# A change to a kernel

A Trainium2 kernel in Tile for eight cores. Each change is traced through the code before it is run; then its result is given, and at the end why.

## The inputs

From the reference program:

~~~python
D_MODEL = 1024
BATCH = 1
SEQ = 1024
DEPTH = 1
MEM_LEN = 256
EXPAND = 2
D_MIX = EXPAND * D_MODEL
GLA_HEADS = 4
GLA_HEAD_K = 128
GLA_HEAD_V = 256
GLA_KEY_WIDTH = GLA_HEADS * GLA_HEAD_K
GLA_VAL_WIDTH = GLA_HEADS * GLA_HEAD_V
GLA_LOWRANK = 16
GLA_GATE_TAU = 16.0
HGRN_HEADS = 4
HGRN_HEAD_DIM = 128
HGRN_WIDTH = HGRN_HEADS * HGRN_HEAD_DIM
LB_FLOOR = 1e-30
XATTN_HEADS = 4
XATTN_HEAD_DIM = 128
XATTN_WIDTH = XATTN_HEADS * XATTN_HEAD_DIM
SPLIT_SIZES = (GLA_KEY_WIDTH, GLA_KEY_WIDTH, GLA_VAL_WIDTH, GLA_LOWRANK,
               HGRN_WIDTH, HGRN_WIDTH, HGRN_WIDTH,
               XATTN_WIDTH,
               D_MIX)
D_IN_PROJ = 6160
CHUNK = 16
NORM_EPS = 1e-6
kernel_name = "hybrid_gla_hgrn2_memxattn_parallel_heads"
_drawn_inputs = setup_float32
def setup_float32(seed: int = 0) -> dict:
    key = jax.random.key(0)
    ks = jax.random.split(key, 14)
    f32 = jnp.float32
    nrm = lambda k, shape, scale: (jax.random.normal(k, shape, f32) * scale).astype(f32)
    return {
        "x": nrm(ks[0], (BATCH, SEQ, D_MODEL), 1.0),
        "mem": nrm(ks[1], (BATCH, MEM_LEN, D_MODEL), 1.0),
        "norm_w": 1.0 + nrm(ks[2], (DEPTH, D_MODEL), 0.1),
        "w_in": nrm(ks[3], (DEPTH, D_MODEL, D_IN_PROJ), D_MODEL ** -0.5),
        "gla_w_gate_up": nrm(ks[4], (DEPTH, GLA_LOWRANK, GLA_KEY_WIDTH), GLA_LOWRANK ** -0.5),
        "gla_b_gate": nrm(ks[5], (DEPTH, GLA_KEY_WIDTH), 0.1),
        "gla_norm_w": 1.0 + nrm(ks[6], (DEPTH, GLA_HEAD_V), 0.1),
        "hgrn_lower_bounds": nrm(ks[7], (DEPTH, HGRN_WIDTH), 0.5),
        "hgrn_norm_w": 1.0 + nrm(ks[8], (DEPTH, HGRN_HEAD_DIM), 0.1),
        "mem_norm_w": 1.0 + nrm(ks[9], (DEPTH, D_MODEL), 0.1),
        "w_mem_kv": nrm(ks[10], (DEPTH, D_MODEL, 2 * XATTN_WIDTH), D_MODEL ** -0.5),
        "xattn_norm_w": 1.0 + nrm(ks[11], (DEPTH, XATTN_HEAD_DIM), 0.1),
        "w_out": nrm(ks[12], (DEPTH, D_MIX, D_MODEL), D_MIX ** -0.5),
        "final_norm_w": 1.0 + nrm(ks[13], (D_MODEL,), 0.1),
    }
def setup_float32(seed=0):
    import zlib
    import numpy as np
    out = dict(_drawn_inputs(seed))
    spreads = {}
    factors = {'gla_b_gate': 3.395}
    for name, (base, spread) in spreads.items():
        noise = np.random.default_rng([zlib.crc32(name.encode()), seed]).standard_normal(out[name].shape)
        drawn = base * np.exp(spread * noise) if base else spread * noise
        out[name] = __import__('jax').numpy.asarray(drawn.astype(out[name].dtype))
    for name, factor in factors.items():
        out[name] = (out[name] * factor).astype(out[name].dtype)
    return out
def setup_inputs():
    return {k: jnp.asarray(v).astype(jnp.bfloat16) for k, v in setup_float32(0).items()}
~~~

## The kernel

This version passes the check below. Parts that the changes do not touch are left out, as marked.

~~~python
import math
import concourse.bass as bass
from concourse import mybir
from concourse.kernels.custom_comms.operand import DstId, remote_transfer
from concourse.libnrt import PhysicalAddress, get_dma_mask_from_physical, logical_to_physical_core_id
BF = mybir.dt.bfloat16
F32 = mybir.dt.float32
AF = mybir.ActivationFunctionType
OP = mybir.AluOpType
EPS = 1e-6
LN_FLOOR = math.log(1e-30)
QSCALE = 128 ** -0.5
BIG = 1e30
SILU_MIN = -40.0
GROUPS = [list(range(8))]
S, D, NK = 1024, 1024, 8
C_GQ, C_GK, C_GV, C_LR, C_HQ, C_HF, C_HI, C_XQ, C_G = 0, 512, 1024, 2048, 2064, 2576, 3088, 3600, 4112
def input_shard_spec():
    return {}
class K:
    def __init__(self, tc, ins, outs):
        self.tc, self.nc, self.ins, self.outs = tc, tc.nc, ins, outs
    def consts(self, pool):
        nc = self.nc
        self.ident = pool.tile([128, 128], BF, name="ident")
        nc.gpsimd.memset(self.ident[:], 0.0)
        nc.gpsimd.affine_select(out=self.ident[:], in_=self.ident[:], pattern=[[-1, 128]], compare_op=OP.not_equal,
                                fill=1.0, base=0, channel_multiplier=1)
        self.eps = pool.tile([128, 1], F32, name="eps")
        nc.gpsimd.memset(self.eps[:], EPS)
        self.lnq = pool.tile([128, 1], F32, name="lnq")
        nc.gpsimd.memset(self.lnq[:], math.log(QSCALE))
        self.ones = pool.tile([128, 128], BF, name="ones")
        nc.gpsimd.memset(self.ones[:], 1.0)
        self.zeros = pool.tile([128, 512], F32, name="zeros")
        nc.gpsimd.memset(self.zeros[:], 0.0)
        self.mask = pool.tile([128, 128], mybir.dt.int16, name="mask")
        nc.gpsimd.memset(self.mask[:], 1)
        nc.gpsimd.affine_select(out=self.mask[:], in_=self.mask[:], pattern=[[1, 128]], compare_op=OP.is_ge,
                                fill=0.0, base=0, channel_multiplier=-1)
    def load_vectors(self, pool, psum, rows, into, at):
        nc = self.nc
        n = rows.shape[0]
        tp = psum.tile([128, 16], BF, name="tp")
        nc.tensor.transpose(tp[:, 0:n], rows[:], self.ident[0:n, 0:n])
        nc.vector.tensor_copy(into[:, at : at + n], tp[:, 0:n])
    def wslice(self, col, n):
        return self.ins["w_in"][0, :, bass.ds(col, n)].rearrange("(k p) c -> p k c", p=128)
    def load_w(self, pool, col, n, name):
        t = pool.tile([128, NK, n], BF, name=name)
        self.nc.sync.dma_start(out=t[:], in_=self.wslice(col, n))
        return t
    def norm_rows(self, x_sb, split, part=None):
        nc, scr = self.nc, self.sx
        junk = scr.tile([128, D], BF, name="junk")[:]
        rs = scr.tile([128, 1], F32, name="rs")[:]
        if split == 2:
            ss = scr.tile([128, 2], F32, name="ss")
            nc.scalar.activation(junk[:, 0:512], x_sb[:, 0:512], AF.Square, accum_out=ss[:, 0:1])
            nc.vector.scalar_tensor_tensor(junk[:, 512:D], x_sb[:, 512:D], 1.0, x_sb[:, 512:D], OP.mult, OP.mult,
                                           accum_out=ss[:, 1:2])
            nc.vector.tensor_tensor(rs, ss[:, 0:1], ss[:, 1:2], OP.add)
        elif split == 1:
            nc.vector.scalar_tensor_tensor(junk, x_sb, 1.0, x_sb, OP.mult, OP.mult, accum_out=rs)
        else:
            nc.scalar.activation(junk, x_sb, AF.Square, accum_out=rs)
        nc.scalar.activation(rs, rs, AF.Ln, bias=self.eps[:], scale=1.0 / D)
        nc.scalar.activation(rs, rs, AF.Exp, scale=-0.5)
        src = x_sb if part is None else part
        h = scr.tile([128, D], BF, name="h_sb", bufs=6)[:, 0 : src.shape[1]]
        nc.vector.tensor_scalar(h, src, rs, None, OP.mult)
        return h
    def transposed(self, psum, h, vec, dst, eng=None):
        nc = self.nc
        for j in range(2):
            tp = psum.tile([128, 4, 128], BF, name="tp")
            for k in range(4):
                nc.tensor.transpose(tp[:, k, :], h[:, (j * 4 + k) * 128 : (j * 4 + k + 1) * 128], self.ident[:])
            nc.vector.tensor_tensor(dst[:, j * 4 : j * 4 + 4, :], tp[:],
                                    vec[:, j * 4 : j * 4 + 4].unsqueeze(2).to_broadcast([128, 4, 128]), OP.mult)
    def x_tile(self, psum, i):
        self.transposed(psum, self.hs[i], self.vecn, self.hT0[:, :, i * 128 : (i + 1) * 128])
    def h_rhs(self, k, half):
        if half == 0:
            return self.hT0[:, k, :].rearrange("p (r s) -> p r s", r=4)
        return self.hT1[:, k // 4 * 4 : k // 4 * 4 + 4, k % 4, :]
    def h_lhsT(self, k, i):
        if i < 4:
            return self.hT0[:, k, i * 128 : (i + 1) * 128]
        return self.hT1[:, k // 4 * 4 + i - 4, k % 4, :]
    def proj(self, psum, w, half, name="pj"):
        nc = self.nc
        p = psum.tile([128, 512], F32, name=name)
        for k in range(NK):
            nc.tensor.matmul(p[:].rearrange("c (r s) -> c r s", r=4), lhsT=w[:, k, :], rhs=self.h_rhs(k, half),
                             start=k == 0, stop=k == NK - 1)
        return p
    def softplus_tail(self, scr, z):
        nc = self.nc
        a = scr.tile([128, 512], F32, name="sp_a")
        nc.scalar.activation(a[:], z, AF.Abs)
        nc.scalar.activation(a[:], a[:], AF.Exp, scale=-1.0)
        l = scr.tile([128, 512], F32, name="sp_l")
        nc.scalar.activation(l[:], a[:], AF.Ln, bias=1.0)
        return l
    def silu(self, one, scr, g, w, name):
        nc = self.nc
        gs = scr.tile([128, 512], BF, name="si_g")
        nc.vector.tensor_scalar(gs[:], g[:], SILU_MIN, None, OP.max)
        e = scr.tile([128, 512], F32, name="si_e")
        nc.scalar.activation(e[:], gs[:], AF.Exp, scale=-1.0)
        nc.scalar.activation(e[:], e[:], AF.Ln, bias=1.0)
        sg = scr.tile([128, 512], BF, name="si_s")
        nc.scalar.activation(sg[:], e[:], AF.Exp, scale=-1.0)
        out = one.tile([128, 512], BF, name=name)
        nc.vector.scalar_tensor_tensor(out[:], gs[:], w, sg[:], OP.mult, OP.mult)
        return out
    def head_out(self, psum, scr, os, sgs, half, blk0, dv):
        nc = self.nc
        ssq = psum.tile([128, 512], F32, name="at")
        for b, o in enumerate(os):
            sq = scr.tile([128, 512], BF, name="ho_sq")
            nc.scalar.activation(sq[:], o[:], AF.Square)
            nc.tensor.matmul(ssq[:], lhsT=self.ones[:], rhs=sq[:], start=b == 0, stop=b == len(os) - 1)
        rs = scr.tile([128, 512], F32, name="ho_rs")
        nc.scalar.activation(rs[:], ssq[:], AF.Ln, bias=self.eps[:], scale=1.0 / dv)
        nc.scalar.activation(rs[:], rs[:], AF.Exp, scale=-0.5)
        for b, (o, sg) in enumerate(zip(os, sgs)):
            t = scr.tile([128, 512], BF, name="ho_t")
            nc.vector.tensor_tensor(t[:], o[:], rs[:], OP.mult)
            nc.vector.tensor_tensor(self.mine[half][:].rearrange("p (h n) b s -> p h n b s", h=2)[:, :, :, blk0 + b, :],
                                    t[:].rearrange("p (n s) -> p n s", n=4).unsqueeze(1).to_broadcast([128, 2, 4, 128]),
                                    sg[:].rearrange("p (n s) -> p n s", n=4).unsqueeze(1).to_broadcast([128, 2, 4, 128]), OP.mult)
    def arms(self):
        for arm in self.tc.SwitchCoreId([mybir.EngineType.Pool], n=128):
            lg = arm.logical
            rank = lg % 8
            node = arm.node_id_4 & 1 if hasattr(arm, "node_id_4") else 0
            phys = [logical_to_physical_core_id(lg - rank + r, node, trn_type="TRN2") for r in range(8)]
            yield rank, lambda to: PhysicalAddress.from_phys(phys[to]), lambda a, to: get_dma_mask_from_physical(phys[a], phys[to])
    def send(self, pa, mask, sem, src, dst):
        self.cc.remote_dma_fused([remote_transfer(dst_ids=[DstId(rid=pa.rid, pnc=pa.pnc)], dma_engine_mask=mask,
                                                  remote_sem=sem.sem, src=src, dst=dst)])
    def send_kv(self):
        for rank, pa, mask in self.arms():
            to = (rank + 4) % 8
            self.send(pa(to), mask(rank, to), self.cc.sems[5], self.kv[:], self.kvr[:])
    def wait_kv(self):
        for rank, pa, mask in self.arms():
            self.cc.wait_inc(self.cc.sems[5], bin(mask((rank + 4) % 8, rank)).count("1"), acquire=[self.kvr[:]])
    def send_mix(self, half):
        sem = self.cc.sems[1 + half]
        self.inc[half] = self.cc.remote_dma_broadcast_einops(
            self.every[half][:], self.mine[half][:].rearrange("p r b s -> p r (b s)"), remote_sem=sem,
            rearrange="R p S f -> S p R f")
def gla_role(kk, head):
    tc, nc, ins = kk.tc, kk.nc, kk.ins
    with tc.sbuf_pool(name="g1", bufs=1) as one, tc.sbuf_pool(name="g2", bufs=2) as two, \
            tc.psum_pool(name="gtp", bufs=2) as ptp, tc.psum_pool(name="gpj", bufs=4) as ppj, \
            tc.psum_pool(name="gat", bufs=2) as pat:
        wv = one.tile([128, NK, 272], BF, name="wv")
        nc.sync.dma_start(out=wv[:, :, 256:272], in_=kk.wslice(C_LR, 16))
        nc.sync.dma_start(out=wv[:, :, 0:256], in_=kk.wslice(C_GV + head * 256, 256))
        wup = one.tile([17, 128], BF, name="wup")
# ... lines 165 to 169 left out
        mss = []
        for i in range(2):
            ms = one.tile([128, D], BF, name=f"ms{i}")
            nc.sync.dma_start(out=ms[:], in_=ins["mem"][0, i * 128 : (i + 1) * 128, :])
            mss.append(ms)
        wmk = one.tile([128, NK, 256], BF, name="wmk")
        for j in range(2):
            nc.sync.dma_start(out=wmk[:, :, j * 128 : j * 128 + 128],
                              in_=ins["w_mem_kv"][0, :, bass.ds(j * 512 + head * 128, 128)].rearrange("(k p) c -> p k c", p=128))
        kk.load_wout()
        mrows = one.tile([8, 128], BF, name="mrows")
        nc.scalar.dma_start(out=mrows[:], in_=ins["mem_norm_w"][0].rearrange("(k p) -> k p", p=128))
        mvec = one.tile([128, 8], F32, name="mvec")
        mT = one.tile([128, NK, 256], BF, name="mT")
        vsb = one.tile([128, 8, 256], BF, name="vsb")
        lrs = one.tile([128, 8, 16], BF, name="lrs")
        lrT = one.tile([17, S], BF, name="lrT")
        nc.gpsimd.memset(lrT[:], 1.0)
        pall = one.tile([128, 9], F32, name="pall")
        nc.vector.memset(pall[:], 0.0)
        cs, eqs, eks, gs, sgs, qts, kts, As, kTs = [], [], [], [], [[], []], [], [], [], []
        rows = one.tile([2, 128], BF, name="vrows")
        nc.scalar.dma_start(out=rows[:], in_=ins["gla_norm_w"][0].rearrange("(k p) -> k p", p=128))
        vec = one.tile([128, 2], F32, name="vec")
        def v_stage(half):
            for i in range(half * 4, half * 4 + 4):
                if i < 3:
                    kk.x_tile(ptp, i + 1)
                pv = ppj.tile([128, 512], F32, name="pj")
                for k in range(NK):
                    nc.tensor.matmul(pv[:, 0:272], lhsT=kk.h_lhsT(k, i), rhs=wv[:, k, :], start=k == 0, stop=k == NK - 1)
                nc.vector.tensor_copy(lrs[:, i, :], pv[:, 256:272])
                nc.scalar.copy(vsb[:, i, :], pv[:, 0:256])
        def memory():
            kk.load_vectors(one, ptp, mrows, mvec, 0)
            for i in range(2):
                kk.transposed(ptp, kk.norm_rows(mss[i][:], 0), mvec, mT[:, :, i * 128 : (i + 1) * 128])
            pm = ppj.tile([128, 512], F32, name="pj")
            for k in range(NK):
                nc.tensor.matmul(pm[:, 0:256], lhsT=wmk[:, k, 0:128], rhs=mT[:, k, :], start=k == 0, stop=k == NK - 1)
            nc.vector.tensor_copy(kk.kv[:, 0:256], pm[:, 0:256])
            pm = ppj.tile([128, 512], F32, name="pj")
            for j in range(2):
                for k in range(NK):
                    nc.tensor.matmul(pm[:, j * 128 : j * 128 + 128], lhsT=mT[:, k, j * 128 : j * 128 + 128],
                                     rhs=wmk[:, k, 128:256], start=k == 0, stop=k == NK - 1)
            nc.scalar.copy(kk.kv[:, 256:512], pm[:, 0:256])
            kk.send_kv()
        def z_stage(half):
            lp = ptp.tile([16, 4, 128], BF, name="tp")
            for n in range(4):
                nc.tensor.transpose(lp[:, n, :], lrs[:, half * 4 + n, :], kk.ident[:])
            nc.vector.tensor_copy(lrT[0:16, half * 512 : half * 512 + 512], lp[:].rearrange("p n s -> p (n s)"))
            z = pat.tile([128, 512], F32, name="at")
            nc.tensor.matmul(z[:], lhsT=wup[:], rhs=lrT[:, half * 512 : half * 512 + 512], start=True, stop=True)
            l = kk.softplus_tail(two, z[:])
            lf = two.tile([128, 512], F32, name="lf")
            nc.vector.scalar_tensor_tensor(lf[:], z[:], 0.0, l[:], OP.min, OP.subtract)
            c = one.tile([128, 4, 128], F32, name=f"c{half}")
            cf = c[:].rearrange("p n s -> p (n s)")
            nc.vector.tensor_tensor_scan(cf, lf[:], kk.zeros[:], 0.0 if half == 0 else cs[0][:, 3, 127:128], OP.add, OP.add)
            cs.append(c)
            d = two.tile([128, 4, 128], F32, name="d")
            nc.vector.tensor_tensor(d[:], c[:], c[:, :, 63:64].to_broadcast([128, 4, 128]), OP.subtract)
            df = d[:].rearrange("p n s -> p (n s)")
            eq = one.tile([128, 512], F32, name=f"eq{half}")
            nc.scalar.activation(eq[:], df, AF.Exp, bias=kk.lnq[:], scale=1.0 / 16)
            ek = one.tile([128, 512], F32, name=f"ek{half}")
            nc.scalar.activation(ek[:], df, AF.Exp, scale=-1.0 / 16)
            nc.vector.tensor_copy(pall[:, 1 + half * 4 : 5 + half * 4], c[:, :, 63])
            g = one.tile([128, 4], F32, name=f"g{half}")
            nc.vector.tensor_tensor(g[:], pall[:, 1 + half * 4 : 5 + half * 4], pall[:, half * 4 : 4 + half * 4], OP.subtract)
            nc.scalar.activation(g[:], g[:], AF.Exp, scale=1.0 / 16)
            eqs.append(eq), eks.append(ek), gs.append(g)
        def gate(half, b):
            gp = kk.proj(ppj, wg[:, :, b * 128 : b * 128 + 128], half)
            sgs[half].append(kk.silu(one, two, gp, vec[:, b : b + 1], f"sg{half}{b}"))
        def qk(half):
            kp = kk.proj(ppj, wk, half)
            kt = one.tile([128, 4, 128], BF, name=f"kt{half}")
            nc.vector.scalar_tensor_tensor(kt[:].rearrange("p n s -> p (n s)"), eks[half][:], BIG, kp[:], OP.min, OP.mult)
            qp = kk.proj(ppj, wq, half)
            qt = one.tile([128, 4, 128], BF, name=f"qt{half}")
            nc.vector.scalar_tensor_tensor(qt[:].rearrange("p n s -> p (n s)"), eqs[half][:], BIG, qp[:], OP.min, OP.mult)
            kts.append(kt), qts.append(qt)
        def scores(half):
            kt, qt = kts[half], qts[half]
            tp = ptp.tile([128, 4, 128], BF, name="tp")
            for n in range(4):
                nc.tensor.transpose(tp[:, n, :], kt[:, n, :], kk.ident[:])
            kT = one.tile([128, 4, 128], BF, name=f"kT{half}")
            nc.scalar.copy(kT[:], tp[:])
            kTs.append(kT)
            at = pat.tile([128, 512], F32, name="at")
            for n in range(4):
                nc.tensor.matmul(at[:, n * 128 : n * 128 + 128], lhsT=kt[:, n, :], rhs=qt[:, n, :], start=True, stop=True)
            a = one.tile([128, 4, 128], BF, name=f"a{half}")
            nc.gpsimd.memset(a[:], 0.0)
            nc.vector.copy_predicated(a[:], kk.mask[:].unsqueeze(1).to_broadcast([128, 4, 128]),
                                      at[:].rearrange("p (n s) -> p n s", n=4))
            As.append(a)
        sbs = [None] * 9
        state = [None]
        def states(half):
            kT = kTs[half]
            for m in range(2):
                kv = ppj.tile([128, 2, 256], F32, name="pj")
                for n in range(2):
                    nc.tensor.matmul(kv[:, n, :], lhsT=kT[:, m * 2 + n, :], rhs=vsb[:, half * 4 + m * 2 + n, :],
                                     start=True, stop=True)
                for n in range(2):
                    ch = half * 4 + m * 2 + n
                    if ch == 7:
                        break
                    g = gs[ch // 4][:, ch % 4 : ch % 4 + 1]
                    u, u2 = state[0], two.tile([128, 256], F32, name="u")
                    if u is None:
                        nc.vector.tensor_copy(u2[:], kv[:, n, :])
                    else:
                        nc.vector.scalar_tensor_tensor(u2[:], u[:], g, kv[:, n, :], OP.mult, OP.add)
                    state[0] = u2
                    if ch % 4 < 3:
                        next_state(ch + 1)
        def next_state(ch):
            sb = one.tile([128, 256], BF, name=f"sb{ch}")
            nc.scalar.activation(sb[:], state[0][:], AF.Copy, scale=gs[ch // 4][:, ch % 4 : ch % 4 + 1])
            sbs[ch] = sb
        def values(half):
            qt, a = qts[half], As[half]
            os = [ppj.tile([128, 512], F32, name="pj") for _ in range(2)]
            for n in range(4):
                ch = half * 4 + n
                for b in range(2):
                    o = os[b][:, n * 128 : n * 128 + 128]
                    nc.tensor.matmul(o, lhsT=vsb[:, ch, b * 128 : b * 128 + 128], rhs=a[:, n, :],
                                     start=True, stop=ch == 0)
                    if ch > 0:
                        nc.tensor.matmul(o, lhsT=sbs[ch][:, b * 128 : b * 128 + 128], rhs=qt[:, n, :], start=False, stop=True)
            kk.head_out(pat, two, os, sgs[half], half, 0, 256)
            kk.send_mix(half)
        with tc.manual_schedule(engines={mybir.EngineType.PE, mybir.EngineType.Activation, mybir.EngineType.DVE}):
            v_stage(0)
        kk.load_vectors(one, ptp, rows, vec, 0)
        z_stage(0)
        gate(0, 0)
        memory()
        gate(0, 1)
        v_stage(1)
        z_stage(1)
        qk(0)
        scores(0)
        states(0)
        gate(1, 0)
        values(0)
        qk(1)
        next_state(4)
        scores(1)
        states(1)
        gate(1, 1)
        values(1)
def hx_role(kk, head):
    tc, nc, ins = kk.tc, kk.nc, kk.ins
    with tc.sbuf_pool(name="h1", bufs=1) as one, tc.sbuf_pool(name="h2", bufs=2) as two, \
            tc.psum_pool(name="htp", bufs=2) as ptp, tc.psum_pool(name="hpj", bufs=4) as ppj, \
            tc.psum_pool(name="hat", bufs=2) as pat:
        whi = kk.load_w(one, C_HI + head * 128, 128, "whi")
        whf = kk.load_w(one, C_HF + head * 128, 128, "whf")
        whq = kk.load_w(one, C_HQ + head * 128, 128, "whq")
        wxq = kk.load_w(one, C_XQ + head * 128, 128, "wxq")
        whg = kk.load_w(one, C_G + 1024 + head * 128, 128, "whg")
        wxg = kk.load_w(one, C_G + 1536 + head * 128, 128, "wxg")
        kk.load_wout()
        rows = one.tile([2, 128], BF, name="vrows")
        for name, at, n in (("hgrn_norm_w", 0, 1), ("xattn_norm_w", 1, 1)):
            nc.scalar.dma_start(out=rows[at : at + n, :], in_=ins[name][0].rearrange("(k p) -> k p", p=128))
        vec = one.tile([128, 2], F32, name="vec")
        mkT = kk.kvr[:, 0:256]
        mv = kk.kvr[:, 256:512].rearrange("p (j v) -> p j v", j=2)
        vsb = one.tile([128, 8, 128], BF, name="vsb")
        pall = one.tile([128, 33], F32, name="pall")
        nc.vector.memset(pall[:], 0.0)
        kis = []
        for I in (1, 2):
            t = one.tile([128, 4, 4, 32], BF, name=f"ki{I}")
            nc.gpsimd.memset(t[:], 0.0)
            kis.append(t)
        c = one.tile([128, 1 + S], F32, name="c")
        nc.vector.memset(c[:, 0:1], 0.0)
        st, sgh, sgx, pTs = [], [], [], []
        def v_stage(half):
            pv = ppj.tile([128, 512], F32, name="pj")
            for n in range(4):
                if half == 0 and n < 3:
                    kk.x_tile(ptp, n + 1)
                for k in range(NK):
                    nc.tensor.matmul(pv[:, n * 128 : n * 128 + 128], lhsT=kk.h_lhsT(k, half * 4 + n), rhs=whi[:, k, :],
                                     start=k == 0, stop=k == NK - 1)
            nc.scalar.copy(vsb[:, half * 4 : half * 4 + 4, :], pv[:].rearrange("p (n v) -> p n v", n=4))
        def z_stage(half):
            zp = kk.proj(ppj, whf, half)
            z = two.tile([128, 512], F32, name="z")
            nc.vector.tensor_scalar(z[:], zp[:], LN_FLOOR, None, OP.max)
            l = kk.softplus_tail(two, z[:])
            lf = two.tile([128, 512], F32, name="lf")
            nc.vector.scalar_tensor_tensor(lf[:], z[:], 0.0, l[:], OP.min, OP.subtract)
            c0 = half * 512
            cf = c[:, 1 + c0 : 513 + c0]
            nc.vector.tensor_tensor_scan(cf, lf[:], kk.zeros[:], c[:, c0 : c0 + 1], OP.add, OP.add)
            c3 = cf.rearrange("p (n s) -> p n s", n=16)
            pv = pall[:, 1 + half * 16 : 17 + half * 16]
            nc.vector.tensor_copy(pv, c3[:, :, 15])
            pb = c3[:, :, 15:16].to_broadcast([128, 16, 32])
            d = two.tile([128, 16, 32], F32, name="d")
            nc.vector.tensor_tensor(d[:], c3, pb, OP.subtract)
            eq = one.tile([128, 512], F32, name=f"eq{half}")
            nc.scalar.activation(eq[:], d[:].rearrange("p n s -> p (n s)"), AF.Exp)
            nc.gpsimd.tensor_tensor(z[:], z[:], c[:, c0 : c0 + 512], OP.add)
            du = two.tile([128, 16, 32], F32, name="du")
            nc.vector.tensor_tensor(du[:], z[:].rearrange("p (n s) -> p n s", n=16), pb, OP.subtract)
            kt = one.tile([128, 4, 4, 32], BF, name=f"kt{half}")
            ktf = kt[:].rearrange("p n j s -> p (n j s)")
            nc.scalar.activation(ktf, du[:].rearrange("p n s -> p (n s)"), AF.Exp, scale=-1.0)
            nc.vector.tensor_scalar(ktf, ktf, BIG, None, OP.min)
            F = one.tile([128, 4, 3, 4], F32, name=f"F{half}")
            p4 = pv.rearrange("p (n j) -> p n j", n=4)
            nc.gpsimd.tensor_tensor(F[:], p4[:, :, 1:4].unsqueeze(3).to_broadcast([128, 4, 3, 4]),
                                    p4.unsqueeze(2).to_broadcast([128, 4, 3, 4]), OP.subtract)
            Ff = F[:].rearrange("p n i j -> p (n i j)")
            nc.gpsimd.tensor_scalar(Ff, Ff, 0.0, None, OP.min)
            nc.scalar.activation(Ff, Ff, AF.Exp)
            fq = one.tile([128, 4, 4], F32, name=f"fq{half}")
            prev = pall[:, half * 16 : half * 16 + 16].rearrange("p (n j) -> p n j", n=4)[:, :, 0:1]
            nc.vector.tensor_tensor(fq[:], p4, prev.to_broadcast([128, 4, 4]), OP.subtract)
            nc.scalar.activation(fq[:], fq[:], AF.Exp)
            st.append((kt, eq, F, fq))
        def x_scores(half):
            qp = kk.proj(ppj, wxq, half)
            xq = two.tile([128, 512], BF, name="xq")
            nc.scalar.copy(xq[:], qp[:])
            mx = two.tile([128, 4], F32, name="mx")
            sm = two.tile([128, 4], F32, name="sm")
            pr = two.tile([128, 4, 256], BF, name="pr")
            for m in range(2):
                sc = pat.tile([128, 2, 256], F32, name="at")
                for n in range(2):
                    nn = m * 2 + n
                    nc.tensor.matmul(sc[:, n, :], lhsT=xq[:, nn * 128 : nn * 128 + 128], rhs=mkT, start=True, stop=True)
                mm = mx[:, m * 2 : m * 2 + 2]
                nc.vector.tensor_reduce(mm, sc[:], mybir.AxisListType.X, OP.max)
                nc.vector.tensor_scalar(mm, mm, -QSCALE, None, OP.mult)
                for n in range(2):
                    nn = m * 2 + n
                    nc.scalar.activation(pr[:, nn, :], sc[:, n, :], AF.Exp, bias=mx[:, nn : nn + 1], scale=QSCALE,
                                         accum_out=sm[:, nn : nn + 1])
            nc.vector.reciprocal(sm[:], sm[:])
            for n in range(4):
                nc.vector.tensor_scalar(pr[:, n, :], pr[:, n, :], sm[:, n : n + 1], None, OP.mult)
            return pr
        def x_values(half, pr):
            pT = two.tile([128, 2, 4, 128], BF, name="pT")
            for j in range(2):
                tp = ptp.tile([128, 4, 128], BF, name="tp")
                for n in range(4):
                    nc.tensor.transpose(tp[:, n, :], pr[:, n, j * 128 : j * 128 + 128], kk.ident[:])
                nc.scalar.copy(pT[:, j], tp[:])
            o = ppj.tile([128, 512], F32, name="pj")
            for j in range(2):
                nc.tensor.matmul(o[:], lhsT=mv[:, j, :], rhs=pT[:, j].rearrange("p n s -> p (n s)"), start=j == 0, stop=j == 1)
            kk.head_out(pat, two, [o], [sgx[half]], half, 1, 128)
        state = [None]
        def hq_stage(half):
            kt, eq, F, fq = st[half]
            qp = kk.proj(ppj, whq, half)
            qt = two.tile([128, 4, 4, 32], BF, name="qt")
            nc.vector.scalar_tensor_tensor(qt[:].rearrange("p n j s -> p (n j s)"), eq[:], BIG, qp[:], OP.min, OP.mult)
            qs = two.tile([128, 4, 4, 32], BF, name="qs")
            nc.vector.tensor_tensor(qs[:].rearrange("p n j s -> p (n j) s"), qt[:].rearrange("p n j s -> p (n j) s"),
                                    fq[:].rearrange("p n j -> p (n j)").unsqueeze(2).to_broadcast([128, 16, 32]), OP.mult)
            return qt, qs
        ubs = [None] * 9
        def next_state(ch):
            ub = one.tile([128, 128], BF, name=f"ub{ch}")
            nc.scalar.copy(ub[:], state[0][:])
            ubs[ch] = ub
        def hgrn_scores(half, qt):
            kt, eq, F, fq = st[half]
            k3 = two.tile([128, 4, 4, 32], BF, name="k3")
# ... lines 457 to 461 left out
            tp = ptp.tile([128, 4, 128], BF, name="tp")
            for n in range(4):
                nc.tensor.transpose(tp[:, n, :], k3[:, n].rearrange("p j s -> p (j s)"), kk.ident[:])
            kT = two.tile([128, 4, 128], BF, name="kT")
            nc.scalar.copy(kT[:], tp[:])
            at = pat.tile([128, 512], F32, name="at")
# ... lines 468 to 471 left out
            a = one.tile([128, 4, 128], BF, name=f"a{half}")
# ... lines 473 to 475 left out
            kv = ppj.tile([128, 4, 128], F32, name="pj")
            for n in range(4):
                nc.tensor.matmul(kv[:, n, :], lhsT=kT[:, n, :], rhs=vsb[:, half * 4 + n, :], start=True, stop=True)
            for n in range(4):
# ... lines 480 to 482 left out
                u, u2 = state[0], two.tile([128, 128], F32, name="u")
# ... lines 484 to 490 left out
        def hgrn_values(half, a, qs):
            o = ppj.tile([128, 512], F32, name="pj")
            for n in range(4):
                ch = half * 4 + n
                on = o[:, n * 128 : n * 128 + 128]
                nc.tensor.matmul(on, lhsT=vsb[:, ch, :], rhs=a[:, n, :], start=True, stop=ch == 0)
                if ch > 0:
                    nc.tensor.matmul(on, lhsT=ubs[ch][:], rhs=qs[:, n].rearrange("p j s -> p (j s)"), start=False, stop=True)
            kk.head_out(pat, two, [o], [sgh[half]], half, 0, 128)
        def gates(w, col, half, name, into):
            into.append(kk.silu(one, two, kk.proj(ppj, w, half), vec[:, col : col + 1], name))
        with tc.manual_schedule(engines={mybir.EngineType.PE, mybir.EngineType.Activation, mybir.EngineType.DVE}):
            v_stage(0)
        kk.load_vectors(one, ptp, rows, vec, 0)
        kk.wait_kv()
        z_stage(0)
        z_stage(1)
        qt, qs = hq_stage(0)
        v_stage(1)
        a = hgrn_scores(0, qt)
        gates(whg, 0, 0, "hsg0", sgh)
        hgrn_values(0, a, qs)
        pr = x_scores(0)
        gates(wxg, 1, 0, "xsg0", sgx)
        x_values(0, pr)
        kk.send_mix(0)
        pr = x_scores(1)
        qt, qs = hq_stage(1)
        a = hgrn_scores(1, qt)
        gates(wxg, 1, 1, "xsg1", sgx)
        x_values(1, pr)
        gates(whg, 0, 1, "hsg1", sgh)
        hgrn_values(1, a, qs)
        kk.send_mix(1)
def kernel(tc, ins, outs):
    nc = tc.nc
    kk = K(tc, ins, outs)
    with tc.sbuf_pool(name="base", bufs=1) as base, tc.sbuf_pool(name="sx", bufs=2) as kk.sx:
        kk.xt = [base.tile([128, D], BF, name=f"xt{i}") for i in range(4)]
        for i in range(4):
            nc.sync.dma_start(out=kk.xt[i][:], in_=ins["x"][0, i * 128 : (i + 1) * 128, :])
        nc.scalar.preload_act_table_set("natural_log_exp_and_others")
        vrows = base.tile([8, 128], BF, name="nrows")
# ... lines 534 to 538 left out
        xi = base.tile([128, D], BF, name="xi")
        nc.sync.dma_start(out=xi[:], in_=ins["x"][0, bass.ds(head * 128 + 512, 128), :])
        xh = base.tile([128, 512], BF, name="xh")
        nc.sync.dma_start(out=xh[:], in_=ins["x"][0, bass.ds(head * 128 + 512, 128), bass.ds(cb, 512)])
        hrows = base.tile([4, 128], BF, name="hrows")
        nc.sync.dma_start(out=hrows[:], in_=ins["norm_w"][0, bass.ds(cb, 512)].rearrange("(k p) -> k p", p=128))
        kk.hT0 = base.tile([128, NK, 512], BF, name="hT0")
        kk.hT1 = base.tile([128, 8, 4, 128], BF, name="hT1")
        kk.mine = [base.tile([128, 8, 2, 128], BF, name=f"mine{j}") for j in range(2)]
        kk.every = [base.tile([128, 8, 256], BF, name=f"every{j}") for j in range(2)]
        kk.kv = base.tile([128, 512], BF, name="kv")
        kk.kvr = base.tile([128, 512], BF, name="kvr")
        kk.vecn = base.tile([128, 8], F32, name="vecn")
        kk.inc = [0, 0]
        own = base.tile([128, 4, 128], BF, name="own")
        vech = base.tile([128, 4], F32, name="vech")
        wo = base.tile([128, 8, 2, 512], BF, name="wo")
        xo = [base.tile([128, 512], BF, name=f"xo{j}") for j in range(2)]
        fw = base.tile([128, 512], BF, name="fw")
        yb = [base.tile([128, 514], BF, name=f"yb{j}") for j in range(2)]
        gath = [base.tile([128, 8, 514], BF, name=f"gath{j}") for j in range(2)]
        def load_wout():
            w = ins["w_out"][0]
            nc.gpsimd.tensor_copy(wo[0:1, :, :, 0:1], kk.hT1[0:1, :, 0:2, 0:1])
            for b in range(2):
                nc.sync.dma_start(out=wo[:, 0:4, b, :], in_=w[0:1024, bass.ds(cb, 512)].rearrange("(r b p) d -> p b r d", b=2, p=128)[:, b])
            for b in range(2):
                nc.sync.dma_start(out=wo[:, 4:8, b, :],
                                  in_=w[1024 + b * 512 : 1536 + b * 512, bass.ds(cb, 512)].rearrange("(r p) d -> p r d", p=128))
            for j in range(2):
                nc.sync.dma_start(out=xo[j][:], in_=ins["x"][0, bass.ds((pid % 4) * 128 + j * 512, 128), bass.ds(cb, 512)])
            nc.sync.dma_start(out=fw[:], in_=ins["final_norm_w"][bass.ds(cb, 512)].unsqueeze(0).to_broadcast([128, 512]))
        kk.load_wout = load_wout
        def gather(cc, j):
            sem = cc.sems[3 + j]
            for rank, pa, mask in kk.arms():
                kk.send(pa(0), mask(rank, 0), sem, yb[j][:], gath[j][:, rank, :])
                if rank == 0:
                    cc.wait_inc(sem, sum(bin(mask(r, 0)).count("1") for r in range(8)), acquire=[gath[j][:]])
        def finish_rows(fo, j):
            g = gath[j]
            fin = fo.tile([128, 4, D], BF, name="fin")
            sv = fo.tile([128, 8], F32, name="sv")
            nc.vector.tensor_tensor(sv[:], g[:, :, 512], g[:, :, 513], OP.add)
            rs = fo.tile([128, 4], F32, name="rs")
# ... lines 584 to 586 left out
            for t in range(4):
# ... lines 588 to 591 left out
                else:
                    nc.scalar.activation(dst, src, AF.Copy, scale=rs[:, t : t + 1])
            for t in range(2):
                (nc.sync, nc.scalar)[t].dma_start(out=outs[0][0, j * 512 + t * 256 : j * 512 + t * 256 + 256].rearrange("(t p) d -> p t d", p=128),
                                                  in_=fin[:, t * 2 : t * 2 + 2, :])
        with tc.collective(replica_groups=GROUPS, shared_outs=[kk.hT1[:], kk.kvr[:]] + [t[:] for t in kk.every] + [t[:] for t in gath],
                           sems=6) as kk.cc:
            cc = kk.cc
            with tc.psum_pool(name="px", bufs=2) as px:
                kk.load_vectors(base, px, vrows, kk.vecn, 0)
                kk.hs = [kk.norm_rows(kk.xt[0][:], 2), kk.norm_rows(kk.xt[1][:], 0)]
                h = kk.norm_rows(xi[:], 0, xh[:])
                kk.x_tile(px, 0)
                kk.load_vectors(base, px, hrows, vech, 0)
                kk.hs += [kk.norm_rows(kk.xt[i][:], 0) for i in (2, 3)]
                tp = px.tile([128, 4, 128], BF, name="tp")
                for k in range(4):
                    nc.tensor.transpose(tp[:, k, :], h[:, k * 128 : (k + 1) * 128], kk.ident[:])
                nc.vector.tensor_tensor(own[:], tp[:], vech[:].unsqueeze(2).to_broadcast([128, 4, 128]), OP.mult)
            inc = cc.remote_dma_broadcast_einops(kk.hT1[:].rearrange("p r k s -> p r (k s)"), own[:].rearrange("p k s -> p (k s)"),
                                                 remote_sem=cc.sems[0], repeat="R p f -> S p R f")
            cc.wait_inc(cc.sems[0], inc, acquire=[kk.hT1[:]])
            with tc.If(pid < 4) as cmp:
                gla_role(kk, head)
            with cmp.Else():
                hx_role(kk, head)
            for j in range(2):
                cc.wait_inc(cc.sems[1 + j], kk.inc[j], acquire=[kk.every[j][:]])
            with tc.psum_pool(name="po", bufs=2) as po, tc.sbuf_pool(name="fo", bufs=2) as fo:
                ps = []
                for j in range(2):
                    p = po.tile([128, 512], F32, name="po")
# ... lines 624 to 628 left out
                for j in range(2):
                    y = fo.tile([128, 512], F32, name="y")
                    nc.vector.tensor_tensor(y[:], ps[j][:], xo[j][:], OP.add)
                    junk = fo.tile([128, 512], BF, name="junk")
                    ss = fo.tile([128, 1], F32, name="ss")
# ... lines 634 to 641 left out
~~~

## The check

Each version is built for the chip and then run in the instruction-level simulator with its race detector on. The run must end, and the outputs must be finite and agree with the reference within bounds. A version can fail by a data race, a semaphore race, a deadlock, NaN or inf, wrong values, a read of memory that it has not written, or a refusal by the build. The simulator fills memory that was never written with NaN and refuses most reads of bytes that still belong to an earlier tile. Tile gives a tile its slot at its first write; tiles of one tag take their slots in the order in which the code first writes them, while other ready work may be reordered; a deadlock over slots is found when the kernel is built.

## Change 1, to the kernel above

~~~diff
--- before.py
+++ after.py
@@ -28,6 +28,8 @@
                                 fill=1.0, base=0, channel_multiplier=1)
         self.eps = pool.tile([128, 1], F32, name="eps")
         nc.gpsimd.memset(self.eps[:], EPS)
+        self.shift = pool.tile([128, 1], F32, name="shift")
+        nc.gpsimd.memset(self.shift[:], -SILU_MIN)
         self.lnq = pool.tile([128, 1], F32, name="lnq")
         nc.gpsimd.memset(self.lnq[:], math.log(QSCALE))
         self.ones = pool.tile([128, 128], BF, name="ones")
@@ -70,16 +72,20 @@
         h = scr.tile([128, D], BF, name="h_sb", bufs=6)[:, 0 : src.shape[1]]
         nc.vector.tensor_scalar(h, src, rs, None, OP.mult)
         return h
-    def transposed(self, psum, h, vec, dst, eng=None):
+    def transposed(self, psum, h, vec, dst, act=False):
         nc = self.nc
         for j in range(2):
             tp = psum.tile([128, 4, 128], BF, name="tp")
             for k in range(4):
                 nc.tensor.transpose(tp[:, k, :], h[:, (j * 4 + k) * 128 : (j * 4 + k + 1) * 128], self.ident[:])
+            if j == 1 and act:
+                for k in range(4):
+                    nc.scalar.activation(dst[:, 4 + k, :], tp[:, k, :], AF.Copy, scale=vec[:, 4 + k : 5 + k])
+                continue
             nc.vector.tensor_tensor(dst[:, j * 4 : j * 4 + 4, :], tp[:],
                                     vec[:, j * 4 : j * 4 + 4].unsqueeze(2).to_broadcast([128, 4, 128]), OP.mult)
     def x_tile(self, psum, i):
-        self.transposed(psum, self.hs[i], self.vecn, self.hT0[:, :, i * 128 : (i + 1) * 128])
+        self.transposed(psum, self.hs[i], self.vecn, self.hT0[:, :, i * 128 : (i + 1) * 128], act=i >= 2)
     def h_rhs(self, k, half):
         if half == 0:
             return self.hT0[:, k, :].rearrange("p (r s) -> p r s", r=4)
@@ -103,8 +109,19 @@
         l = scr.tile([128, 512], F32, name="sp_l")
         nc.scalar.activation(l[:], a[:], AF.Ln, bias=1.0)
         return l
-    def silu(self, one, scr, g, w, name):
+    def silu(self, one, scr, g, w, name, act=False):
         nc = self.nc
+        if act:
+            r = scr.tile([128, 512], F32, name="si_r")
+            nc.scalar.activation(r[:], g[:], AF.Relu, bias=self.shift[:])
+            e = scr.tile([128, 512], F32, name="si_e")
+            nc.scalar.activation(e[:], r[:], AF.Exp, bias=self.shift[:], scale=-1.0)
+            nc.scalar.activation(e[:], e[:], AF.Ln, bias=1.0)
+            sg = scr.tile([128, 512], F32, name="si_s32")
+            nc.scalar.activation(sg[:], e[:], AF.Exp, scale=-1.0)
+            out = one.tile([128, 512], BF, name=name)
+            nc.vector.scalar_tensor_tensor(out[:], r[:], SILU_MIN, sg[:], OP.add, OP.mult)
+            return out
         gs = scr.tile([128, 512], BF, name="si_g")
         nc.vector.tensor_scalar(gs[:], g[:], SILU_MIN, None, OP.max)
         e = scr.tile([128, 512], F32, name="si_e")
@@ -115,7 +132,7 @@
         out = one.tile([128, 512], BF, name=name)
         nc.vector.scalar_tensor_tensor(out[:], gs[:], w, sg[:], OP.mult, OP.mult)
         return out
-    def head_out(self, psum, scr, os, sgs, half, blk0, dv):
+    def head_out(self, psum, scr, os, sgs, half, blk0, dv, w=None):
         nc = self.nc
         ssq = psum.tile([128, 512], F32, name="at")
         for b, o in enumerate(os):
@@ -127,7 +144,10 @@
         nc.scalar.activation(rs[:], rs[:], AF.Exp, scale=-0.5)
         for b, (o, sg) in enumerate(zip(os, sgs)):
             t = scr.tile([128, 512], BF, name="ho_t")
-            nc.vector.tensor_tensor(t[:], o[:], rs[:], OP.mult)
+            if w is None:
+                nc.vector.tensor_tensor(t[:], o[:], rs[:], OP.mult)
+            else:
+                nc.vector.scalar_tensor_tensor(t[:], o[:], w, rs[:], OP.mult, OP.mult)
             nc.vector.tensor_tensor(self.mine[half][:].rearrange("p (h n) b s -> p h n b s", h=2)[:, :, :, blk0 + b, :],
                                     t[:].rearrange("p (n s) -> p n s", n=4).unsqueeze(1).to_broadcast([128, 2, 4, 128]),
                                     sg[:].rearrange("p (n s) -> p n s", n=4).unsqueeze(1).to_broadcast([128, 2, 4, 128]), OP.mult)
@@ -192,18 +212,34 @@
         nc.scalar.dma_start(out=rows[:], in_=ins["gla_norm_w"][0].rearrange("(k p) -> k p", p=128))
         vec = one.tile([128, 2], F32, name="vec")
         def v_stage(half):
-            for i in range(half * 4, half * 4 + 4):
-                if i < 3:
-                    kk.x_tile(ptp, i + 1)
+            def project(i):
                 pv = ppj.tile([128, 512], F32, name="pj")
                 for k in range(NK):
                     nc.tensor.matmul(pv[:, 0:272], lhsT=kk.h_lhsT(k, i), rhs=wv[:, k, :], start=k == 0, stop=k == NK - 1)
+                return i, pv
+            def store(i, pv):
                 nc.vector.tensor_copy(lrs[:, i, :], pv[:, 256:272])
                 nc.scalar.copy(vsb[:, i, :], pv[:, 0:256])
+            if half == 0:
+                for i in range(3):
+                    kk.x_tile(ptp, i)
+                p0 = project(0)
+                kk.x_tile(ptp, 3)
+                p1 = project(1)
+                store(*p0)
+                kk.share_rows(ptp)
+                p2 = project(2)
+                store(*p1)
+                p3 = project(3)
+                store(*p2)
+                store(*p3)
+            else:
+                for i in range(4, 8):
+                    store(*project(i))
         def memory():
             kk.load_vectors(one, ptp, mrows, mvec, 0)
             for i in range(2):
-                kk.transposed(ptp, kk.norm_rows(mss[i][:], 0), mvec, mT[:, :, i * 128 : (i + 1) * 128])
+                kk.transposed(ptp, mh[i], mvec, mT[:, :, i * 128 : (i + 1) * 128])
             pm = ppj.tile([128, 512], F32, name="pj")
             for k in range(NK):
                 nc.tensor.matmul(pm[:, 0:256], lhsT=wmk[:, k, 0:128], rhs=mT[:, k, :], start=k == 0, stop=k == NK - 1)
@@ -309,24 +345,26 @@
             kk.send_mix(half)
         with tc.manual_schedule(engines={mybir.EngineType.PE, mybir.EngineType.Activation, mybir.EngineType.DVE}):
             v_stage(0)
-        kk.load_vectors(one, ptp, rows, vec, 0)
-        z_stage(0)
-        gate(0, 0)
-        memory()
-        gate(0, 1)
-        v_stage(1)
-        z_stage(1)
-        qk(0)
-        scores(0)
-        states(0)
-        gate(1, 0)
-        values(0)
-        qk(1)
-        next_state(4)
-        scores(1)
-        states(1)
-        gate(1, 1)
-        values(1)
+        mh = [kk.norm_rows(mss[i][:], 0) for i in range(2)]
+        with tc.manual_schedule(engines={mybir.EngineType.PE}):
+            kk.load_vectors(one, ptp, rows, vec, 0)
+            gate(0, 0)
+            z_stage(0)
+            gate(0, 1)
+            memory()
+            v_stage(1)
+            z_stage(1)
+            qk(0)
+            scores(0)
+            states(0)
+            gate(1, 0)
+            values(0)
+            qk(1)
+            next_state(4)
+            scores(1)
+            states(1)
+            gate(1, 1)
+            values(1)
 def hx_role(kk, head):
     tc, nc, ins = kk.tc, kk.nc, kk.ins
     with tc.sbuf_pool(name="h1", bufs=1) as one, tc.sbuf_pool(name="h2", bufs=2) as two, \
@@ -358,12 +396,22 @@
         st, sgh, sgx, pTs = [], [], [], []
         def v_stage(half):
             pv = ppj.tile([128, 512], F32, name="pj")
-            for n in range(4):
-                if half == 0 and n < 3:
-                    kk.x_tile(ptp, n + 1)
+            def project(n):
                 for k in range(NK):
                     nc.tensor.matmul(pv[:, n * 128 : n * 128 + 128], lhsT=kk.h_lhsT(k, half * 4 + n), rhs=whi[:, k, :],
                                      start=k == 0, stop=k == NK - 1)
+            if half == 0:
+                for i in range(3):
+                    kk.x_tile(ptp, i)
+                project(0)
+                kk.x_tile(ptp, 3)
+                project(1)
+                kk.share_rows(ptp)
+                project(2)
+                project(3)
+            else:
+                for n in range(4):
+                    project(n)
             nc.scalar.copy(vsb[:, half * 4 : half * 4 + 4, :], pv[:].rearrange("p (n v) -> p n v", n=4))
         def z_stage(half):
             zp = kk.proj(ppj, whf, half)
@@ -385,7 +433,7 @@
             nc.scalar.activation(eq[:], d[:].rearrange("p n s -> p (n s)"), AF.Exp)
             nc.gpsimd.tensor_tensor(z[:], z[:], c[:, c0 : c0 + 512], OP.add)
             du = two.tile([128, 16, 32], F32, name="du")
-            nc.vector.tensor_tensor(du[:], z[:].rearrange("p (n s) -> p n s", n=16), pb, OP.subtract)
+            (nc.vector, nc.gpsimd)[half].tensor_tensor(du[:], z[:].rearrange("p (n s) -> p n s", n=16), pb, OP.subtract)
             kt = one.tile([128, 4, 4, 32], BF, name=f"kt{half}")
             ktf = kt[:].rearrange("p n j s -> p (n j s)")
             nc.scalar.activation(ktf, du[:].rearrange("p n s -> p (n s)"), AF.Exp, scale=-1.0)
@@ -402,10 +450,12 @@
             nc.vector.tensor_tensor(fq[:], p4, prev.to_broadcast([128, 4, 4]), OP.subtract)
             nc.scalar.activation(fq[:], fq[:], AF.Exp)
             st.append((kt, eq, F, fq))
-        def x_scores(half):
+        def x_queries(half):
             qp = kk.proj(ppj, wxq, half)
             xq = two.tile([128, 512], BF, name="xq")
             nc.scalar.copy(xq[:], qp[:])
+            return xq
+        def x_scores(half, xq):
             mx = two.tile([128, 4], F32, name="mx")
             sm = two.tile([128, 4], F32, name="sm")
             pr = two.tile([128, 4, 256], BF, name="pr")
@@ -435,7 +485,7 @@
             o = ppj.tile([128, 512], F32, name="pj")
             for j in range(2):
                 nc.tensor.matmul(o[:], lhsT=mv[:, j, :], rhs=pT[:, j].rearrange("p n s -> p (n s)"), start=j == 0, stop=j == 1)
-            kk.head_out(pat, two, [o], [sgx[half]], half, 1, 128)
+            kk.head_out(pat, two, [o], [sgx[half]], half, 1, 128, vec[:, 1:2])
         state = [None]
         def hq_stage(half):
             kt, eq, F, fq = st[half]
@@ -496,32 +546,35 @@
                 nc.tensor.matmul(on, lhsT=vsb[:, ch, :], rhs=a[:, n, :], start=True, stop=ch == 0)
                 if ch > 0:
                     nc.tensor.matmul(on, lhsT=ubs[ch][:], rhs=qs[:, n].rearrange("p j s -> p (j s)"), start=False, stop=True)
-            kk.head_out(pat, two, [o], [sgh[half]], half, 0, 128)
+            kk.head_out(pat, two, [o], [sgh[half]], half, 0, 128, vec[:, 0:1])
         def gates(w, col, half, name, into):
-            into.append(kk.silu(one, two, kk.proj(ppj, w, half), vec[:, col : col + 1], name))
+            into.append(kk.silu(one, two, kk.proj(ppj, w, half), None, name, act=True))
         with tc.manual_schedule(engines={mybir.EngineType.PE, mybir.EngineType.Activation, mybir.EngineType.DVE}):
             v_stage(0)
-        kk.load_vectors(one, ptp, rows, vec, 0)
-        kk.wait_kv()
-        z_stage(0)
-        z_stage(1)
-        qt, qs = hq_stage(0)
-        v_stage(1)
-        a = hgrn_scores(0, qt)
-        gates(whg, 0, 0, "hsg0", sgh)
-        hgrn_values(0, a, qs)
-        pr = x_scores(0)
-        gates(wxg, 1, 0, "xsg0", sgx)
-        x_values(0, pr)
-        kk.send_mix(0)
-        pr = x_scores(1)
-        qt, qs = hq_stage(1)
-        a = hgrn_scores(1, qt)
-        gates(wxg, 1, 1, "xsg1", sgx)
-        x_values(1, pr)
-        gates(whg, 0, 1, "hsg1", sgh)
-        hgrn_values(1, a, qs)
-        kk.send_mix(1)
+        with tc.manual_schedule(engines={mybir.EngineType.PE}):
+            kk.load_vectors(one, ptp, rows, vec, 0)
+            kk.wait_kv()
+            z_stage(0)
+            xq = [x_queries(0)]
+            z_stage(1)
+            q0 = hq_stage(0)
+            v_stage(1)
+            gates(whg, 0, 0, "hsg0", sgh)
+            xq.append(x_queries(1))
+            a0 = hgrn_scores(0, q0[0])
+            pr0 = x_scores(0, xq[0])
+            q1 = hq_stage(1)
+            hgrn_values(0, a0, q0[1])
+            gates(wxg, 1, 0, "xsg0", sgx)
+            x_values(0, pr0)
+            kk.send_mix(0)
+            pr1 = x_scores(1, xq[1])
+            a1 = hgrn_scores(1, q1[0])
+            gates(wxg, 1, 1, "xsg1", sgx)
+            x_values(1, pr1)
+            gates(whg, 0, 1, "hsg1", sgh)
+            hgrn_values(1, a1, q1[1])
+            kk.send_mix(1)
 def kernel(tc, ins, outs):
     nc = tc.nc
     kk = K(tc, ins, outs)
@@ -597,20 +650,23 @@
         with tc.collective(replica_groups=GROUPS, shared_outs=[kk.hT1[:], kk.kvr[:]] + [t[:] for t in kk.every] + [t[:] for t in gath],
                            sems=6) as kk.cc:
             cc = kk.cc
-            with tc.psum_pool(name="px", bufs=2) as px:
+            ALL = {mybir.EngineType.PE, mybir.EngineType.Activation, mybir.EngineType.DVE}
+            with tc.psum_pool(name="px", bufs=2) as px, tc.manual_schedule(engines=ALL):
                 kk.load_vectors(base, px, vrows, kk.vecn, 0)
                 kk.hs = [kk.norm_rows(kk.xt[0][:], 2), kk.norm_rows(kk.xt[1][:], 0)]
-                h = kk.norm_rows(xi[:], 0, xh[:])
-                kk.x_tile(px, 0)
+                kk.hs += [kk.norm_rows(kk.xt[i][:], 0) for i in (2, 3)]
+                hi = kk.norm_rows(xi[:], 0, xh[:])
                 kk.load_vectors(base, px, hrows, vech, 0)
-                kk.hs += [kk.norm_rows(kk.xt[i][:], 0) for i in (2, 3)]
-                tp = px.tile([128, 4, 128], BF, name="tp")
+            def share_rows(psum):
+                tp = psum.tile([128, 4, 128], BF, name="tp")
                 for k in range(4):
-                    nc.tensor.transpose(tp[:, k, :], h[:, k * 128 : (k + 1) * 128], kk.ident[:])
+                    nc.tensor.transpose(tp[:, k, :], hi[:, k * 128 : (k + 1) * 128], kk.ident[:])
                 nc.vector.tensor_tensor(own[:], tp[:], vech[:].unsqueeze(2).to_broadcast([128, 4, 128]), OP.mult)
-            inc = cc.remote_dma_broadcast_einops(kk.hT1[:].rearrange("p r k s -> p r (k s)"), own[:].rearrange("p k s -> p (k s)"),
-                                                 remote_sem=cc.sems[0], repeat="R p f -> S p R f")
-            cc.wait_inc(cc.sems[0], inc, acquire=[kk.hT1[:]])
+                inc = cc.remote_dma_broadcast_einops(kk.hT1[:].rearrange("p r k s -> p r (k s)"),
+                                                     own[:].rearrange("p k s -> p (k s)"),
+                                                     remote_sem=cc.sems[0], repeat="R p f -> S p R f")
+                cc.wait_inc(cc.sems[0], inc, acquire=[kk.hT1[:]])
+            kk.share_rows = share_rows
             with tc.If(pid < 4) as cmp:
                 gla_role(kk, head)
             with cmp.Else():
~~~

### Trace

1. Hunks in order.
   - `consts`: new `shift` [128,1] F32, set to 40.
   - `transposed`: an `act` path for j == 1, four ScalarE copies out of `tp`. `x_tile` sets it for i >= 2.
   - `silu`: an `act` path with tags `si_r`, `si_e`, `si_s32`.
   - `head_out`: optional `w`.
   - `gla_role`: `v_stage` is split into `project` and `store`, calls all four `x_tile`s and then `kk.share_rows(ptp)`. `mh` is made before the PE manual schedule, and `gate(0, 0)` precedes `z_stage(0)`.
   - `hx_role`: the same for `v_stage`. `du` of half 1 goes to GpSimd, `x_scores` is split from `x_queries`, gates use `act`, the weight moves to `head_out`, and the order is new.
   - `kernel`: the px block loses `x_tile(px, 0)` and the `own` transposes. The broadcast on `sems[0]` and its `wait_inc(... acquire=[kk.hT1[:]])` move into `share_rows`, run inside the branches.

2. `shift` and the silu arithmetic. `r = Relu(g + 40)` is max(g, -40) + 40. `Exp(-r + 40)` is exp(-max(g, -40)), at most e^40, about 2.4e17, finite in F32. Then `Ln(e + 1)` and `Exp(-that)` give the sigmoid, and `(r + SILU_MIN) * sg` is the clamped g times it. The rounding of g + 40 is about 4e-6 absolute. For g = 0, r = 40 and the output is 0. `bias=self.shift[:]` is a [128,1] SBUF operand, and the memset in `consts` writes it. Does the norm weight get lost? `gates` passes None, but `head_out` now takes `vec[:, 0:1]` for hgrn and `vec[:, 1:2]` for xattn, the columns filled by `rows` 0 and 1. The product is unchanged.

3. `head_out` with `w`: `scalar_tensor_tensor(t[:], o[:], w, rs[:], ...)` has one PSUM tensor (`o`), one SBUF tensor and a pointer scalar. The PSUM page of the Trainium skill allows VectorE one tensor input from PSUM, so the operand set is legal. `du` for half 1 on GpSimd reads `z` and `c`, both SBUF, so the rule against PSUM is not touched.

4. `transposed` with `act`: `dst[:, 4 + k, :]` for k = 0..3 covers blocks 4..7, and DVE writes 0..3 for j = 0. Scale columns are `vec[:, 4+k : 5+k]`, F32. Every block of `hT0` is written for i = 0..3, now all in `v_stage(0)`. `project(0)` reads columns 0..127, written by `x_tile(0)`; `project(3)` follows `x_tile(3)`.

5. Slots under the manual schedules.
   - `tp` has 2 buffers. Each `x_tile` takes two, and each is drained by DVE or ACT before any instruction that waits on a later `tp`. First trip: tiles 1 and 2 for i = 0; tile 3 waits only for the DVE multiply of tile 1, which is at the head of DVE's list.
   - In GLA, `pj` holds p0..p3, four tiles for four buffers. `store(*p0)` comes in DVE order after `x_tile(3)`'s multiply, whose transposes do not wait on p0. No cycle.
   - In hx, `xq` has two tiles for 2 buffers, `qt`/`qs` of q0 and q1 likewise, and `pr` likewise. Each projection in `pj` is drained by a copy or multiply that needs no later PE work.

6. `h_sb` has 6 buffers. `hs` takes 4, `hi` the fifth, `mh[0]` the sixth, and `mh[1]`, the seventh, reuses `mh[0]`'s slot. `mh[0]` is last read by its own transposes in `memory()`, which stand before those of `mh[1]` on PE. That closes. Space grows in hx by `si_r` and `si_s32` (8 KiB) less `si_g` and `si_s` (4 KiB); the total cannot be formed with lines left out, but growth is small.

7. Cross-core waits. All eight cores call `share_rows` in `v_stage(0)`, in both branches. Each issues its broadcast before its own wait on `sems[0]`. `wait_kv` in hx comes after, and `send_kv` in GLA needs only `kv` and local work. No circular wait is visible. `h_rhs(k, 1)` and `h_lhsT` with i >= 4 read `hT1` only in `v_stage(1)` and later, after `share_rows`.

8. Who else reads `hT1`? The wait used to stand before `tc.If`, so everything in the roles followed it. `load_wout` is not in the diff and begins with
   `nc.gpsimd.tensor_copy(wo[0:1, :, :, 0:1], kk.hT1[0:1, :, 0:2, 0:1])`.
   That reads partition 0, all 8 rows r, k = 0 and 1, column 0: 16 bf16 elements. `gla_role` calls `kk.load_wout()` right after the `wmk` loads; `hx_role` calls it right after `wxg`. Both calls stand above `v_stage(0)`.

9. Does anything write those bytes earlier after the change? `hT1` is allocated in `base`, listed in `shared_outs`, and filled only by the broadcast in `share_rows`. No memset or local copy to it is printed; lines 534 to 538 and 624 to 628 are left out, and the latter come after the roles. In the old order the printed sequence was broadcast, `wait_inc` with `acquire=[kk.hT1[:]]`, then `load_wout`, so the copy read received rows and held back the `wo` loads. In the new order the copy is written first, with no acquire before it. Tile derives dependencies from the order of accesses, so the read cannot be tied to a later write; it can only make the later write wait.

10. Could the value be harmless? The later DMAs into `wo[:, 0:4, b, :]` and `wo[:, 4:8, b, :]` for b = 0, 1 overwrite all 16 copied elements, so the result itself need not be spoiled. The read is still of never-written memory, which the simulator holds as NaN, and the check fails such a read. It happens on all eight cores, in both branches.

11. Is it also a race? Peers write `hT1` remotely. Whether the readiness signal for `hT1` follows this Pool read is not shown by the printed lines, and the Trainium skill does not say. A race is possible; the unwritten read is certain from the printed order and is earlier in time, since it precedes even this core's own send.

12. Weighing: arithmetic, operands, slots and cross-core waits close. The moved wait leaves `load_wout`'s copy of `hT1` ahead of the only write to it. The forecast is a read of memory never written; ranked behind it are a data race on the same bytes and a NaN noticed in the copied elements.

Verdict before the run: it reads memory that it has not written, or goes out of bounds (chance of passing: 8 in 100).

### Result

The version read memory that it had not written, or went out of bounds.

~~~text
concourse.bass_interp.WorkerFailure: Worker process crashed during simulation: 1 (exit code 1), 2 (exit code 1), 3 (exit code 1), 4 (exit code 1), 5 (exit code 1), 6 (exit code 1), 7 (exit code 1), 8 (exit code 1)
Worker 1 raised RuntimeError: Attempt to read data for sbuf tensor hT1_143 (id: 22) accessed memory that's uninitialized
(The other workers' errors are in this exception's `raised`, and on stderr.)
~~~

## Trying a fix

Steps 8 to 10 found it: the message's uninitialized sbuf tensor `hT1_143` is `kk.hT1`, read by the `nc.gpsimd.tensor_copy` in `load_wout`, in workers 1 to 8. That gate must follow `share_rows`, so both roles call `kk.load_wout()` after `v_stage(0)`, keeping the delayed broadcast.

~~~diff
--- before.py
+++ after.py
@@ -197,5 +197,4 @@
             nc.sync.dma_start(out=wmk[:, :, j * 128 : j * 128 + 128],
                               in_=ins["w_mem_kv"][0, :, bass.ds(j * 512 + head * 128, 128)].rearrange("(k p) c -> p k c", p=128))
-        kk.load_wout()
         mrows = one.tile([8, 128], BF, name="mrows")
         nc.scalar.dma_start(out=mrows[:], in_=ins["mem_norm_w"][0].rearrange("(k p) -> k p", p=128))
@@ -346,4 +345,5 @@
         with tc.manual_schedule(engines={mybir.EngineType.PE, mybir.EngineType.Activation, mybir.EngineType.DVE}):
             v_stage(0)
+        kk.load_wout()
         mh = [kk.norm_rows(mss[i][:], 0) for i in range(2)]
         with tc.manual_schedule(engines={mybir.EngineType.PE}):
@@ -377,5 +377,4 @@
         whg = kk.load_w(one, C_G + 1024 + head * 128, 128, "whg")
         wxg = kk.load_w(one, C_G + 1536 + head * 128, 128, "wxg")
-        kk.load_wout()
         rows = one.tile([2, 128], BF, name="vrows")
         for name, at, n in (("hgrn_norm_w", 0, 1), ("xattn_norm_w", 1, 1)):
@@ -552,4 +551,5 @@
         with tc.manual_schedule(engines={mybir.EngineType.PE, mybir.EngineType.Activation, mybir.EngineType.DVE}):
             v_stage(0)
+        kk.load_wout()
         with tc.manual_schedule(engines={mybir.EngineType.PE}):
             kk.load_vectors(one, ptp, rows, vec, 0)
~~~

The Pool copy now follows the broadcast and its `wait_inc` with `acquire=[kk.hT1[:]]` in both arms, so it reads received rows. The `wo` loads still finish before their readers after the join, and no tile is added. The risk is that Pool waits for peers, but each core's own send precedes the copy. A second fault in the reordered schedules or the new silu path may have been hidden. Chance of passing: 80 in 100.

The patched version passed the check.

The run confirms that calling `kk.load_wout()` after `v_stage(0)` in both roles clears the read; the patched version was not run on a chip. This cures the fault: the copy again follows the acquire. Through the copy, the `wo` loads again wait for the received rows, as they did before the change. The `xo` and `fw` loads touch neither `wo` nor `hT1`, so the copy itself does not bind them. The try says "in workers 1 to 8"; the message prints the error of Worker 1 alone, and for the others only exit code 1.

## Why change 1 failed

The rule is what `wait_inc` means: by default it executes nothing, and of this core's accesses to the buffers in `acquire=` it binds only the later ones. An access written above it carries no wait for the rows. Before the change, the broadcast and the acquire stood above `tc.If`, so `load_wout` was safe wherever a role called it.

On a chip (not run) the copied elements are overwritten by the `wo` loads, which cover all rows r, both b and every column, so stale bytes alone would not spoil the output. Whether a peer's push could overlap the early read is not shown; even then the value read is discarded. Likely only the checker objects.

The trace in hindsight. The forecast was right, by the real cause. Steps 8 and 9 decided it. Step 10 recounts correctly: 8 rows times 2 values of k gives 16 elements, all overwritten later. Step 6's sums hold: two F32 tags of 2 KiB and two buffers are 8 KiB, less 4 KiB. One clause of step 7 is false: in `hx_role` `z_stage(1)` stands above `v_stage(1)` and reads `hT1` through `h_rhs(k, 1)`, so `hT1` is not read only in `v_stage(1)` and later. That read still follows `share_rows`, so the step's conclusion holds. One clause of step 5 is also false: not every projection in `pj` is drained by a copy or multiply. In `hx_role` the projection of `z_stage` is drained by a max and those of the gates by a Relu. Neither needs later PE work, so no cycle follows.

Step 11's race is left open; the message neither shows nor excludes it, and in the patched version the acquire precedes the copy. The slot and space steps are supported by the patched version, which keeps those lines and passed. Step 9 rested partly on lines 534 to 538, left out; the message bears it out.

To carry over. When a broadcast and its `wait_inc(... acquire=...)` move later, list every access to the acquired buffer that relied on the wait, including a small copy inside a helper used to hold back loads, and check that each one still comes after the acquire.
